# A change to a kernel

A Trainium2 kernel in Tile. Each change is traced through the code before it is run; then its result is given, and at the end why.

## The inputs

From the reference program:

~~~python
D_MODEL = 1024
BATCH = 1
SEQ = 256
DEPTH = 2
MEM_LEN = 256
HEAD_DIM = 64
LRU_WIDTH = 256
LRU_BLOCKS = 4
LRU_BLOCK = LRU_WIDTH // LRU_BLOCKS
CONV_WIDTH = 4
LRU_C = 8.0
FOX_HEADS = 8
FOX_WIDTH = FOX_HEADS * HEAD_DIM
RET_HEADS = 4
RET_WIDTH = RET_HEADS * HEAD_DIM
MIX_WIDTH = LRU_WIDTH + FOX_WIDTH + RET_WIDTH
SPLIT_SIZES = (LRU_WIDTH, LRU_WIDTH, FOX_WIDTH, FOX_WIDTH, FOX_WIDTH, FOX_HEADS, RET_WIDTH, RET_WIDTH, RET_WIDTH, RET_WIDTH)
IN_WIDTH = sum(SPLIT_SIZES)
CROSS_HEADS = 4
CROSS_HEAD_DIM = D_MODEL // CROSS_HEADS
D_FF = ((8 * D_MODEL + 3 * 256 - 1) // (3 * 256)) * 256
Q_BLOCK = 128
RET_CHUNK = 128
ROPE_THETA = 10000.0
EPS = 1e-6
NSA_HEADS = 8
NSA_KV_HEADS = 2
CMP_LEN = 32
CMP_STRIDE = 16
CMP_HIDDEN = 256
SLC_LEN = 64
SLC_TOPN = 16
NSA_WINDOW = 512
FORCE_SCORE = 1e4
SB_HEADS = 4
SWA_HEADS = 4
SWA_KV_HEADS = 2
SWA_WINDOW = 128
NUM_BUCKETS = 32
MAX_DISTANCE = 128
N_BIAS_HEADS = NSA_HEADS + SWA_HEADS
D_FF_2 = 2816
NORM_EPS = 1e-6
def setup_inputs(seed=0):
    out = dict(first_inputs(seed))
    for name, value in second_inputs(seed + 1).items():
        if name != "x":
            out[name + "_2"] = value
    return out
def setup_inputs(seed=0):
    import zlib
    import numpy as np
    out = dict(_drawn_inputs(seed))
    spreads = {}
    factors = {'post_mix_g': 2.709,
     'b_rg': 8.0,
     'b_ig': 8.0,
     'pre_cross_g': 3.152,
     'post_cross_g': 2.76,
     'pre_ffn_g': 2.673,
     'post_ffn_g': 3.909,
     'ffn1_norm_2': 8.0,
     'mix_norm_2': 8.0,
     'nsa_q_norm_2': 8.0,
     'nsa_k_norm_2': 8.0,
     'nsa_cmp_k_w1_2': 2.901,
     'nsa_cmp_k_w2_2': 2.865,
     'swa_q_norm_2': 8.0,
     'swa_k_norm_2': 8.0,
     'swa_sinks_2': 42.338,
     'ffn2_norm_2': 8.0}
    for name, (base, spread) in spreads.items():
        noise = np.random.default_rng([zlib.crc32(name.encode()), seed]).standard_normal(out[name].shape)
        drawn = base * np.exp(spread * noise) if base else spread * noise
        out[name] = __import__('jax').numpy.asarray(drawn.astype(out[name].dtype))
    for name, factor in factors.items():
        out[name] = (out[name] * factor).astype(out[name].dtype)
    return out
~~~

## The kernel

This version passes the check below. Parts that the changes do not touch are left out, as marked.

~~~python
import math
from contextlib import ExitStack
import concourse.bass as bass
import concourse.tile as tile
from concourse import mybir
from concourse._compat import with_exitstack
F32 = mybir.dt.float32
F32R = mybir.dt.float32r
BF16 = mybir.dt.bfloat16
I32 = mybir.dt.int32
AF = mybir.ActivationFunctionType
ALU = mybir.AluOpType
AX = mybir.AxisListType
PSUM = bass.MemoryType.PSUM
DRAM = bass.MemoryType.DRAM
DEPTH, D, S, P = 2, 1024, 256, 128
FF = 2816
EPS = 1e-6
NEG = -1e30
NPIECE = 6
# ... lines 21 to 37 left out
class Weights:
    def __init__(self, nc, ctx, tc):
        self.nc = nc
        self.raw_pool = ctx.enter_context(tc.tile_pool(name="w_raw", bufs=NRAW))
# ... lines 42 to 47 stand in the diff
            a = min(a_chunk, k1 - k)
            ci = len(self.chunks)
            self.chunks.append((ap[k * P : (k + a) * P, c0:c1].rearrange("(a p) n -> p a n", p=P), a, b))
            for j in range(0, a, a_piece):
                n = min(a_piece, a - j)
                self.pieces.append([ci, j, n, b, split, j + n >= a, None, list(range(k + j, k + j + n))])
    def start(self, n):
        self.raw = {}
        for _ in range(n):
# ... lines 57 to 66 left out
    def _make_upto(self, n):
        nc = self.nc
        n = min(n, len(self.pieces))
        while self.made < n:
            p = self.pieces[self.made]
            ci, j, a, b, split, last = p[:6]
            if ci >= self.loaded:
                return
            raw = self.raw[ci][:, j : j + a, :]
            if split:
                hi = self.pool.tile([P, PIECE], F32R, tag="hi", name=f"whi{self.made}")
                lo = self.pool.tile([P, PIECE], F32R, tag="lo", name=f"wlo{self.made}")
                flat = raw.rearrange("p a n -> p (a n)")
                nc.scalar.copy(hi[:, : a * b], flat)
                nc.vector.tensor_sub(lo[:, : a * b], flat, hi[:, : a * b].bitcast(F32))
                p[6] = (hi[:, : a * b].rearrange("p (a n) -> p a n", a=a), lo[:, : a * b].rearrange("p (a n) -> p a n", a=a))
                if last:
                    self.made += 1
                    del self.raw[ci]
                    self._load()
                    continue
            else:
                p[6] = (raw, None)
            self.made += 1
    def take(self):
        i = self.taken
        self.taken += 1
# ... lines 94 to 99 stand in the diff
        p = self.pieces[i]
        if not p[4] and p[5]:
# ... lines 102 to 108 stand in the diff
    def dump(name, ap):
        if dbg and name in dbg:
            nc.sync.dma_start(dbg[name], ap)
    ctx.enter_context(tc.manual_schedule())
    count = [0]
    def nm(s):
        count[0] += 1
        return f"{s}_{count[0]}"
    cpool = ctx.enter_context(tc.tile_pool(name="const", bufs=1))
    W = Weights(nc, ctx, tc)
    tpool = ctx.enter_context(tc.tile_pool(name="tpool", bufs=2))
    gpool = ctx.enter_context(tc.tile_pool(name="gpool", bufs=2))
# ... lines 121 to 134 stand in the diff
        hi = tpool.tile([P, 8, S], F32R, tag="thi", name=nm("thi"))
        lo = tpool.tile([P, 8, S], F32R, tag="tlo", name=nm("tlo"))
        return Split(hi, lo)
    def put(dst_hi, dst_lo, src, engine=None):
        nc.scalar.copy(dst_hi, src)
        nc.vector.tensor_sub(dst_lo, src, dst_hi.bitcast(F32))
    sides = []
    def side(gen):
        sides.append(gen)
    def pump(n=3):
        moved = False
        for g in list(sides[:n]):
            try:
                next(g)
            except StopIteration:
                sides.remove(g)
            moved = True
        return moved
    def need(T, kt, t):
        while (kt, t) not in T.ready:
# ... lines 155 to 159 left out
        nc.tensor.matmul(ps, xhi, whi, start=start, stop=False)
        nc.tensor.matmul(ps, xhi, wlo, start=False, stop=False)
        nc.tensor.matmul(ps, xlo, whi, start=False, stop=stop)
    def mm_nat(dst, T, t, piece, first, last):
        hi, lo, kts, _ = piece
# ... lines 165 to 172 left out
    def nat_blocks(T, blocks, skew=0):
        seq = []
        for n, mk, cb in blocks:
            seq += [(i, n, mk, cb, {}) if i == 0 else (i, n, mk, cb, None) for i in range(n)]
        state = {}
        cur = None
        items = []
        for i, n, mk, cb, st in seq:
            if st is not None:
                cur = {"dst": None, "mk": mk}
            items.append((i, n, cb, cur))
        def run(item, piece, t):
            i, n, cb, st = item
            if st["dst"] is None:
                st["dst"] = st["mk"]()
            mm_nat(st["dst"][0], T, t, piece, i == 0, i == n - 1)
            if t == 1 and i == n - 1 and cb:
                cb(st["dst"][1])
        held = []
        for k in range(min(skew, len(items))):
            piece = W.take()
            if k == skew - 1:
                need(T, 7, 1)
            run(items[k], piece, 0)
            held.append(piece)
        for k, piece in enumerate(held):
            run(items[k], piece, 1)
            W.done(piece[3])
            pump()
        for k in range(len(held), len(items)):
            piece = W.take()
            run(items[k], piece, 0)
            run(items[k], piece, 1)
            W.done(piece[3])
            pump()
# ... lines 208 to 210 left out
    def stat_block(T, npieces, ncb, cb, dst=None):
        a = dst if dst is not None else acc()
        for i in range(npieces):
            piece = W.take()
            hi, lo, kts, idx = piece
            for j, kt in enumerate(kts):
                need(T, kt, 0)
                need(T, kt, 1)
                for c in range(ncb):
                    ps = a[:, c * S : (c + 1) * S]
                    cs = slice(c * P, (c + 1) * P)
                    first, last = i == 0 and j == 0, i == npieces - 1 and j == len(kts) - 1
# ... lines 223 to 228 left out
    def out_rows(kt_of, npieces, tail, chain, early=False):
        accs = (acc(), acc())
        dst = lambda t, c, e: accs[t][:, c:e]
        held = []
        for i in range(npieces):
            hi, lo, kts, idx = W.take()
            T, base = kt_of(kts[0])
            piece = (hi, lo, [k - base for k in kts], idx)
            if i < npieces - tail:
                for t in (0, 1):
                    mm_nat(dst, T, t, piece, i == 0, False)
                W.done(idx)
                pump()
            else:
                mm_nat(dst, T, 0, piece, i == 0, i == npieces - 1)
# ... lines 244 to 274 stand in the diff
            if not early:
# ... lines 276 to 281 stand in the diff
        t = pool.tile([P, hi_ - lo_], F32, tag=f"c_{name}", name=nm(name), bufs=1)
        nc.sync.dma_start(t, cst[:, lo_:hi_])
        return t
    ident = const(cpool, "ident")
# ... lines 286 to 289 left out
    def bcast_row(pool, row, n, tag, bufs=None):
# ... lines 291 to 305 left out
        ps = aux()
# ... lines 307 to 314 left out
        def __init__(self, g_row, T=None):
# ... lines 316 to 358 left out
        for c0, c1 in FBLOCKS:
# ... lines 360 to 362 left out
    def ffn(T, chain_maker, n_fill):
        with tc.tile_pool(name=nm("ffn"), bufs=2) as fp:
# ... lines 365 to 367 left out
            hold = {}
            def gate_done(a):
# ... lines 370 to 395 left out
            for c0, c1 in FBLOCKS:
                n = c1 - c0
                np_ = 4 if n == 512 else 2
# ... lines 399 to 405 stand in the diff
        w = I["w_in"][l]
        for c0 in (1536, 2568):
            W.plan(w, c0, c0 + 512, 0, 8, 4, 2)
        W.plan(w, 2048, 2056, 0, 8, 8, 8)
        for c0 in (1024, 512, 0, 2056):
# ... lines 411 to 432 left out
    def mixer1(l, T, cos, sin, next_maker):
        with tc.tile_pool(name=nm("mix1"), bufs=2) as mp:
            one = lambda shape, tag, dt=F32: mp.tile(shape, dt, tag=tag, name=nm(tag), bufs=1)
# ... lines 436 to 493 left out
                    sc = mp.tile([P, 384], F32, tag="sc", name=nm("sc"))
# ... lines 495 to 610 left out
            def ret():
# ... lines 612 to 614 left out
                ry = one([P, 2, S], "thr")
                for t in (0, 1):
                    ps = aux()
                    for c in range(4):
# ... lines 619 to 625 stand in the diff
                    if i < 3:
                        decays.append(load_decay(i + 1))
                    if i >= 1:
                        h = i - 1
                        pv(ob.rearrange("p (t n) -> p t n", t=2)[:, :, h * 64 : h * 64 + 64], st.pop(h), rvg[:, :, h * 64 : h * 64 + 64])
                    if i < 4:
                        b, r = i // 2, (i % 2) * 64
                        rs = slice(r, r + 64)
# ... lines 634 to 685 left out
        ps = aux()
# ... lines 687 to 691 left out
    def pv(dst, w, v):
        nc.tensor.matmul(dst[:, 0, :], w[0], v[:, 0, :], start=True, stop=True)
        nc.tensor.matmul(dst[:, 1, :], w[1], v[:, 0, :], start=True, stop=False)
        nc.tensor.matmul(dst[:, 1, :], w[2], v[:, 1, :], start=False, stop=True)
    def plan_cross(l):
        plan_fill(units["cross", l])
        for c0 in range(0, D, 256):
# ... lines 699 to 751 left out
    def cross(l, T, next_maker):
        with tc.tile_pool(name=nm("cross"), bufs=2) as mp:
            def load_kv(h):
                out_ = []
                for kind in ("k", "v"):
                    t = mp.tile([P, 2, S], F32, tag=f"m{kind}", name=nm(f"m{kind}"))
                    nc.sync.dma_start(t.rearrange("p b n -> p (b n)"), kvd[l, kind][h])
# ... lines 759 to 764 stand in the diff
                if h < 3:
                    kv[h + 1] = load_kv(h + 1)
                ps = aux()
# ... lines 768 to 770 left out
                ngm, sums = sm(2, "ngm"), sm(2, "csum")
                nc.vector.tensor_reduce(ngm, ps.rearrange("p (t k) -> p t k", t=2), axis=AX.X, op=ALU.max, negate=True)
                pr = mp.tile([P, 2, S], F32, tag="cpr", name=nm("cpr"))
# ... lines 774 to 780 left out
                ps = aux()
                for t in (0, 1):
                    for c in (0, 1):
                        nc.tensor.transpose(ps[:, c * S + t * P : c * S + (t + 1) * P], pr[:, t, c * P : (c + 1) * P], ident)
# ... lines 785 to 791 stand in the diff
                ov = ob.rearrange("p (d q) -> p d q", d=2)
                put(O.hi[:, 2 * h : 2 * h + 2, :], O.lo[:, 2 * h : 2 * h + 2, :], ov)
                for kt in (2 * h, 2 * h + 1):
                    O.ready.add((kt, 0))
                    O.ready.add((kt, 1))
            def q_done(h):
                def f(a):
                    qT = mp.tile([P, 2, S], F32, tag="cqT", name=nm("cqT"))
                    nc.scalar.activation(qT.rearrange("p c q -> p (c q)"), a[:, :512], AF.Copy, scale=1.0 / 16)
                    side(head(h, qT))
                return f
# ... lines 803 to 809 stand in the diff
        pi_ = cpool.tile([P, 2], I32, tag="pos_i", name="pos_i")
        pf = cpool.tile([P, 2], F32, tag="pos_f", name="pos_f")
        nc.sync.dma_start(pi_, I["positions"][0].rearrange("(t p) -> p t", p=P))
        fr = const(cpool, "freq")
# ... lines 814 to 816 left out
        for dst, shift in ((sin, 0.0), (cos, 0.25)):
# ... lines 818 to 824 left out
            c1 = 6.28125
            c2 = float(int((TWO_PI - c1) * 2 ** 20)) / 2 ** 20
            for c in (c1, c2, TWO_PI - c1 - c2):
                nc.vector.scalar_tensor_tensor(a, n, -c, a, op0=ALU.mult, op1=ALU.add)
            if shift:
                nc.vector.tensor_scalar(a, a, TWO_PI * shift, None, op0=ALU.add)
# ... lines 831 to 895 stand in the diff
            wv = one([P, 2, P], "wv")
            vsw = one([P, 2, 2, P], "vsw")
            qT = one([P, 4, S], "qT")
            kT = one([P, 2, S], "kT")
            wqT = one([P, 2, S], "wqT")
            wkT = one([P, S], "wkT")
            gate = one([P, 2, 24], "gate")
# ... lines 903 to 906 left out
            nsnk = one([P, 4], "nsnk")
            nc.vector.tensor_scalar(nsnk, snk, -1.0, None, op0=ALU.mult)
            gd = lambda t_: t_.rearrange("p (a d) -> p a d", d=64)
            halves = lambda a: a.rearrange("p (t n) -> p t n", t=2)
            def load_bias(h):
# ... lines 912 to 919 stand in the diff
                return sc
            def scores(q, k, rs):
                ps = aux()
# ... lines 923 to 933 stand in the diff
            def svwq_done(a):
                v = halves(a)
                nc.scalar.copy(sv, v[:, :, :S])
                hold["wqk"] = w = t4()
                for t in (0, 1):
                    nc.scalar.copy(w[:, t * 384 : t * 384 + S].rearrange("p (r g d) -> p g r d", r=2, g=2),
                                   v[:, t, S:].rearrange("p (g r d) -> p g r d", g=2, r=2))
            def wkv_done(a):
                v = halves(a)
# ... lines 943 to 950 stand in the diff
                s12, r12 = sm(12, "s12"), sm(12, "r12")
                yield
                nc.vector.tensor_reduce(s12, gd(sq), axis=AX.X, op=ALU.add)
                rsqrt_eps(r12, s12, 1.0 / 64)
                nc.vector.tensor_tensor(gd(sq), gd(w), r12.unsqueeze(2).to_broadcast([P, 12, 64]), op=ALU.mult)
# ... lines 956 to 964 left out
                ngm, sums = mp.tile([P, 8], F32, tag="wng", name=nm("wng")), mp.tile([P, 8], F32, tag="wsm", name=nm("wsm"))
                bias = [load_bias(8)]
                st = {}
                for i in range(4 + 3):
# ... lines 969 to 985 stand in the diff
                                        snk.unsqueeze(2).to_broadcast([P, 4, 2]), op=ALU.add)
# ... lines 987 to 993 stand in the diff
                for t in (0, 1):
                    to_T(Y, halves(y)[:, t, :], t, 6, 2)
            def sqk_done(a):
# ... lines 997 to 1003 stand in the diff
                st = {}
                for i in range(4 + 3):
# ... lines 1006 to 1012 stand in the diff
                        z, s = st.pop(i - 2)
                        ps = aux()
# ... lines 1015 to 1019 left out
                        st["w", i - 2] = z
                    if i < 4:
                        b, rs = i // 2, slice((i % 2) * 64, (i % 2) * 64 + 64)
# ... lines 1023 to 1029 stand in the diff
                        nc.scalar.activation(s, z, AF.Abs)
                        nc.scalar.activation(s, s, AF.Exp, scale=-1.0)
                        nc.scalar.activation(s, s, AF.Ln, bias=1.0)
# ... lines 1033 to 1039 stand in the diff
            def nq_done(a):
                n = t4()
                nc.scalar.activation(n, a, AF.Square)
                s16, r16 = sm(16, "s16"), sm(16, "r16")
                nc.vector.tensor_reduce(s16, gd(n), axis=AX.X, op=ALU.add)
# ... lines 1045 to 1056 left out
            def nkv_done(a):
# ... lines 1058 to 1064 left out
                nc.vector.tensor_copy(vsw[:, 0], v[:, :, 384:])
            def nwin_done(a):
                v = halves(a)
                kk = hold["kk"]
                nc.vector.tensor_copy(kk[:, :, 1, :], v[:, :, :P])
# ... lines 1070 to 1075 stand in the diff
                yield
                pos = pcol(l, 20, 16)
                for k in (0, 1):
                    ps = aux()
                    for g in (0, 1):
                        for t in (0, 1):
                            nc.tensor.transpose(ps[:, g * S + t * P : g * S + (t + 1) * P], halves(d)[:, t, (2 * k + g) * P : (2 * k + g + 1) * P], ident)
                    for g in (0, 1):
                        for u in (0, 1):
                            rs = slice(u * 64, u * 64 + 64)
                            base = ps[rs, g * S + u : g * S + S]
                            win = bass.AP(tensor=base.tensor, offset=base.offset, ap=[list(base.ap[0]), [2, 16], [16, 15]])
                            nc.vector.tensor_tensor(blocks[rs, k, :, g * 15 : g * 15 + 15], win, pos[rs].unsqueeze(2).to_broadcast([64, 16, 15]), op=ALU.add)
                    yield
                hold["blocks_ready"] = True
            def compress_mm():
                while "blocks_ready" not in hold:
                    assert pump()
                for k in (0, 1):
                    ps = aux()
                    for i in (0, 1):
                        raw, _, kts, idx = W.take()
# ... lines 1098 to 1101 left out
                        W.done(idx)
                    hh, th = mp.tile([P, 2, 30], F32, tag="hh", name=nm("hh")), mp.tile([P, 2, 30], F32, tag="hth", name=nm("hth"))
                    v = ps[:, :60].rearrange("p (b m) -> p b m", b=2)
                    nc.scalar.activation(hh, v, AF.Copy, scale=0.5)
# ... lines 1106 to 1112 stand in the diff
                sq = t2()
                nc.scalar.activation(sq, kv, AF.Square)
                nc.vector.tensor_scalar(gate, gate, 0.5, 0.5, op0=ALU.mult, op1=ALU.add)
                yield
                s8, r8 = sm(8, "s8"), sm(8, "r8")
                nc.vector.tensor_reduce(s8, gd(sq), axis=AX.X, op=ALU.add)
                rsqrt_eps(r8, s8, 1.0 / 64)
                nc.vector.tensor_tensor(gd(kv), gd(kv), r8.unsqueeze(2).to_broadcast([P, 8, 64]), op=ALU.mult)
                yield
                ps = aux()
                for b in (0, 1):
                    for t in (0, 1):
# ... lines 1125 to 1171 stand in the diff
                    nc.tensor.matmul(ps[:, t * S : (t + 1) * S], pcT[:, t * P : (t + 1) * P], vbd[:, g * S : (g + 1) * S], start=True, stop=True)
                nc.vector.tensor_tensor(y, ps, y, op=ALU.add)
                yield
                for t in (0, 1):
# ... lines 1176 to 1183 stand in the diff
                kbd, vmask, valid = const(mp, "kbd"), const(mp, "vbd"), const(mp, "cvalid")
                bc = one([P, S], "bc")[:, :240]
                nc.sync.dma_start(bc, bcmp)
                hk, tk = hold["hid", 0]
                hv, tv = hold["hid", 1]
# ... lines 1189 to 1243 left out
                pcT = hold["pcT"] = one([P, S], "bc")
                nc.scalar.copy(pcT, ps[:, :S])
                yield
            th = []
            def gate_done(a):
# ... lines 1249 to 1260 stand in the diff
                dst = lambda t, c, e: accs[t][:, c:e]
                held = [W.take() for _ in range(n)]
                for t in (0, 1):
                    for i, (hi, lo, kts, idx) in enumerate(held):
                        mm_nat(dst, Y, t, (hi, lo, [kt0 + k for k in kts], idx), i == 0, i == n - 1)
                        if t == 1:
                            W.done(idx)
                            pump()
                    m = merged[t]
                    for c in (0, 1):
                        cs = slice(c * 512, (c + 1) * 512)
                        gt = halves(th[g0 + c])[:, t, :]
                        if first:
                            nc.vector.scalar_tensor_tensor(m[:, cs], gt, 1.0, accs[t][:, cs], op0=ALU.add, op1=ALU.mult)
                        else:
# ... lines 1276 to 1282 stand in the diff
            up(0, 4, 4, False)
            def merged_T(t):
                to_T(M, merged[t], t, 0, 4)
                yield
                to_T(M, merged[t][:, 512:], t, 4, 4)
# ... lines 1288 to 1294 stand in the diff
        return chain.next
    stop = upto if upto is not None else 10 ** 9
    units = {("mixer1", 0): 5, ("cross", 0): 3, ("ffn", 0): 1, ("next", 0): 1, ("mixer1", 1): 3, ("cross", 1): 3, ("ffn", 1): 0, ("next", 1): 0}
# ... lines 1298 to 1327 left out
    for _ in range(NRAW - 1):
# ... lines 1329 to 1339 left out
    if phases[0][0] == "mixer1":
        mem["pool"] = block1.enter_context(tc.tile_pool(name="mem", bufs=1))
# ... lines 1342 to 1348 stand in the diff
        elif ph == "cross":
            cur = cross(l, cur.T, maker(i))
        elif ph == "ffn":
# ... lines 1352 to 1360 stand in the diff
                cur = ffn(cur.T, maker(i), 0)
# ... lines 1362 to 1401 left out
    c32 = np.zeros((32, 863), np.float32)
    c32[bucket(rev), np.arange(383)] = 1.0
    c32[bucket(fwd), 383 + np.arange(480)] = 1.0
    um = np.zeros((12, 383), np.float32)
# ... lines 1406 to 1429 left out
    data = {name: _np.ascontiguousarray(inputs[name]) for name in _INS}
# ... lines 1431 to 1440 left out
~~~

## The check

Each version is built for the chip and then run in the instruction-level simulator with its race detector on. The run must end, and the outputs must be finite and agree with the reference within bounds. A version can fail by a data race, a semaphore race, a deadlock, NaN or inf, wrong values, a read of memory that it has not written, or a refusal by the build. The simulator fills memory that was never written with NaN and refuses most reads of bytes that still belong to an earlier tile. Tile gives a tile its slot at its first write; tiles of one tag take their slots in the order in which the code first writes them, while other ready work may be reordered; a deadlock over slots is found when the kernel is built. The race detector takes semaphore waits and drains, with what follows from them, as order. Queue order serves between TensorE's matmuls and transposes, except in the row-tile case below; on another engine it does not order a compute instruction's write after an earlier compute instruction's read, whatever the distance. It also counts as data races, when nothing orders them, two engines on one PSUM bank and 32-partition quadrant, reads included; two matmuls from different row tiles of one tiling mode into one bank and quadrant; and two Pool instructions in which different Q7 cores both read or both write the same 16 partitions, the cores being counted from each operand's start partition. A wait on an engine's compute instruction covers its earlier compute instructions. Most reads of SBUF or PSUM bytes last written under another tensor's name are refused, padding included.

## Change 1, to the kernel above

~~~diff
--- before.py
+++ after.py
@@ -42,6 +42,7 @@
         self.pool = ctx.enter_context(tc.tile_pool(name="w_split", bufs=NPIECE))
         self.chunks, self.pieces = [], []
         self.loaded = self.made = self.taken = self.done_n = 0
+        self.limit = None
     def plan(self, ap, c0, c1, k0, k1, a_chunk, a_piece, split=True):
         b = c1 - c0
         for k in range(k0, k1, a_chunk):
@@ -94,6 +95,12 @@
         self._make_upto(i + 1)
         assert self.made > i, "a piece is asked for before its buffers are free"
         return self.pieces[i][6] + (self.pieces[i][7], i)
+    def refill(self):
+        n = self.done_n + NPIECE - 1
+        self._make_upto(n if self.limit is None else min(n, self.limit))
+    def allow(self, n):
+        self.limit = None if n is None else self.made + n
+        self.refill()
     def done(self, i):
         assert i == self.done_n
         self.done_n += 1
@@ -102,7 +109,7 @@
             del self.raw[p[0]]
             self._load()
         p[6] = None
-        self._make_upto(self.done_n + NPIECE - 1)
+        self.refill()
 @with_exitstack
 def tile_two_blocks(ctx, tc, I, out, upto=None, dbg=None, start=0):
     nc = tc.nc
@@ -121,14 +128,14 @@
     small = ctx.enter_context(tc.tile_pool(name="small", bufs=4))
     ps_acc = ctx.enter_context(tc.tile_pool(name="ps_acc", bufs=2, space=PSUM))
     ps_aux = ctx.enter_context(tc.tile_pool(name="ps_aux", bufs=2, space=PSUM))
-    ps_o = ctx.enter_context(tc.tile_pool(name="ps_o", bufs=2, space=PSUM))
+    ps_o = ctx.enter_context(tc.tile_pool(name="ps_o", bufs=1, space=PSUM))
     dpool = ctx.enter_context(tc.tile_pool(name="dram", bufs=1, space=DRAM))
     def acc():
         return ps_acc.tile([P, 1024], F32, tag="acc", name=nm("acc"))
     def aux():
         return ps_aux.tile([P, 512], F32, tag="aux", name=nm("aux"))
-    def obank():
-        return ps_o.tile([P, 512], F32, tag="o", name=nm("o"))
+    def obank(tag="o0"):
+        return ps_o.tile([P, 512], F32, tag=tag, name=nm("o"))
     def sm(n, tag="sm"):
         return small.tile([P, n], F32, tag=f"{tag}{n}", name=nm(tag))
     def split_T():
@@ -244,31 +251,39 @@
                 held.append((T, piece, i))
         steps = chain.pre(0, accs[0])
         for T, piece, i in held:
-            next(steps, None)
+            W.allow(0)
+            more = next(steps, 0) is None
             if early and i == npieces - 1:
-                run_all(steps)
                 run_all(chain.tr(0))
             mm_nat(dst, T, 1, piece, i == 0, i == npieces - 1)
             W.done(piece[3])
-        run_all(steps)
+            if more:
+                W.allow(1)
         return accs[1]
     def run_all(gen):
         for _ in gen:
             pass
     def into_next(chain, y1, n, both, early=False):
         steps = chain.pre(1, y1)
+        W.allow(0)
+        next(steps, None)
+        W.allow(1)
         if both:
             for i, _ in enumerate(fill_steps(n)):
-                if i == 2:
+                if i == 1:
                     run_all(chain.tr(0))
+                W.allow(0)
                 next(steps, None)
+                W.allow(1 if i < 2 else None)
                 if i == 2 * n - 2:
                     run_all(chain.tr(1))
         elif n:
             for i, _ in enumerate(fill_steps(n)):
                 if i == 0:
                     run_all(chain.tr(0))
+                W.allow(0)
                 next(steps, None)
+                W.allow(1)
             run_all(steps)
             side(chain.tr(1))
         else:
@@ -276,6 +291,7 @@
                 run_all(chain.tr(0))
             run_all(steps)
             side(chain.tr(1))
+        W.allow(None)
     cst, c32d, prmd = I["c128"], I["c32"], I["prm"]
     def const(pool, name, dt=F32, tag=None):
         lo_, hi_ = C128[name]
@@ -399,7 +415,7 @@
                 blocks += [(np_, set_n(n), gate_done), (np_, dst_tiles, up_done(c0, n))]
             nat_blocks(T, blocks, skew=4)
             chain = chain_maker()
-            y1 = out_rows(lambda k: (A, 0), FF // P, 6, chain, not n_fill)
+            y1 = out_rows(lambda k: (A, 0), FF // P, 5, chain, not n_fill)
             into_next(chain, y1, n_fill, False, not n_fill)
         return chain.next
     def plan_mixer1(l):
@@ -619,7 +635,7 @@
                         nc.tensor.transpose(ps[:, c * P : (c + 1) * P], rot[:, t, c * P : (c + 1) * P], ident)
                     nc.scalar.copy(rqkT[:, :, t * P : (t + 1) * P], ps.rearrange("p (c q) -> p c q", c=4))
                     yield
-                ob = obank()
+                ob = obank("o1")
                 st = {}
                 decays = [load_decay(0)]
                 for i in range(4 + 1):
@@ -759,6 +775,8 @@
                     out_.append(t)
                 return out_
             kv = {0: load_kv(0)}
+            bias = (bias_rows, bias_squares)[l](mp)
+            side(bias)
             O = split_T()
             def head(h, qT):
                 kT, v = kv.pop(h)
@@ -785,7 +803,7 @@
                 pt = mp.tile([P, 2, S], F32, tag="cpt", name=nm("cpt"))
                 nc.scalar.copy(pt.rearrange("p c q -> p (c q)"), ps)
                 yield
-                ob = obank()
+                ob = obank(f"o{h % 2}")
                 for d in (0, 1):
                     for c in (0, 1):
                         nc.tensor.matmul(ob[:, d * S : (d + 1) * S], v[:, c, d * P : (d + 1) * P], pt[:, c, :], start=c == 0, stop=c == 1)
@@ -803,7 +821,9 @@
             for h in range(4):
                 stat_block(T, 2, 2, q_done(h))
             chain = next_maker()
-            y1 = out_rows(lambda k: (O, 0), 8, 6, chain)
+            while bias in sides:
+                pump()
+            y1 = out_rows(lambda k: (O, 0), 8, 5, chain)
             into_next(chain, y1, units["ffn", l], False)
         return chain.next
     def rotary_tables():
@@ -831,65 +851,78 @@
             nc.vector.tensor_scalar(a, a, math.pi, -math.pi, op0=ALU.min, op1=ALU.max)
             yield
             nc.scalar.activation(dst.rearrange("p t f -> p (t f)"), a, AF.Sin)
-    def bias_tables():
-        tiles = dpool.tile([12, P, S], F32, tag="btiles", name="btiles")
-        cmp_ = dpool.tile([P, 240], F32, tag="bcmp", name="bcmp")
-        ud = dpool.tile([12, 384], F32, tag="ud", name="ud")
-        with tc.tile_pool(name="bias", bufs=1) as bp:
-            c32 = bp.tile([32, 863], F32, name="c32s")
-            rb = bp.tile([32, 12], F32, name="rb")
-            um = bp.tile([12, 383], F32, name="um")
-            u = bp.tile([12, 384], F32, name="u")
-            for t, s_ in ((c32, c32d), (rb, I["rel_bias_2"]), (um, I["umask"])):
-                nc.sync.dma_start(t, s_)
-            anti, cmask = const(bp, "anti"), const(bp, "cmask")
+    btiles = dpool.tile([12, P, S], F32, tag="btiles", name="btiles")
+    bcmp = dpool.tile([P, 240], F32, tag="bcmp", name="bcmp")
+    ud = dpool.tile([12, 384], F32, tag="ud", name="ud")
+    def bias_rows(bp):
+        one = lambda shape, tag: bp.tile(shape, F32, tag=tag, name=nm(tag), bufs=1)
+        c32, rb, um, u = one([32, 863], "c32"), one([32, 12], "rb"), one([12, 383], "um"), one([12, 384], "u")
+        for t, s_ in ((c32, c32d), (rb, I["rel_bias_2"]), (um, I["umask"])):
+            nc.sync.dma_start(t, s_)
+        cmask = const(bp, "cmask")
+        nc.gpsimd.memset(u[:, 383:], 0.0)
+        for _ in range(3):
+            yield
+        ps = aux()
+        nc.tensor.matmul(ps[:12, :383], rb, c32[:, :383], start=True, stop=True)
+        nc.vector.tensor_tensor(u[:, :383], ps[:12, :383], um, op=ALU.add)
+        nc.sync.dma_start(ud, u)
+        yield
+        ps = aux()
+        for t in (0, 1):
+            for n in range(15):
+                off = 383 + 255 + t * P - 31 - 16 * n
+                o = (t * 15 + n) * 8
+                nc.tensor.matmul(ps[:, o : o + 8], c32[:, off : off + P], rb[:, :8], start=True, stop=True)
+        bc = one([P, 2, 4, 2, 15], "bc")
+        for t in (0, 1):
+            nc.vector.tensor_tensor(bc[:, t], ps[:, t * 120 : (t + 1) * 120].rearrange("p (n g r) -> p r g n", g=2, r=4),
+                                    cmask[:, t * 15 : (t + 1) * 15].unsqueeze(1).unsqueeze(1).to_broadcast([P, 4, 2, 15]), op=ALU.add)
+        nc.sync.dma_start(bcmp, bc.rearrange("p t r g n -> p (t r g n)"))
+    def bias_squares(bp):
+        anti = const(bp, "anti")
+        hks = []
+        def load(h):
+            hk = bp.tile([P, 2, S], F32, tag="hk", name=nm("hk"))
+            nc.sync.dma_start(hk, bass.AP(tensor=ud.tensor, offset=ud.offset + h * 384, ap=[[1, P], [384, 2], [1, S]]))
+            hks.append(hk)
+        load(0)
+        for h in range(0, 12, 2):
+            if h + 2 < 12:
+                load(h + 2)
+            yield
             ps = aux()
-            nc.tensor.matmul(ps[:12, :383], rb, c32[:, :383], start=True, stop=True)
-            nc.gpsimd.memset(u[:, 383:], 0.0)
-            nc.vector.tensor_tensor(u[:, :383], ps[:12, :383], um, op=ALU.add)
-            nc.sync.dma_start(ud, u)
-            ps = aux()
-            for t in (0, 1):
-                for n in range(15):
-                    off = 383 + 255 + t * P - 31 - 16 * n
-                    o = (t * 15 + n) * 8
-                    nc.tensor.matmul(ps[:, o : o + 8], c32[:, off : off + P], rb[:, :8], start=True, stop=True)
-            bc = bp.tile([P, 2, 4, 2, 15], F32, name="bc")
-            for t in (0, 1):
-                nc.vector.tensor_tensor(bc[:, t], ps[:, t * 120 : (t + 1) * 120].rearrange("p (n g r) -> p r g n", g=2, r=4),
-                                        cmask[:, t * 15 : (t + 1) * 15].unsqueeze(1).unsqueeze(1).to_broadcast([P, 4, 2, 15]), op=ALU.add)
-            nc.sync.dma_start(cmp_, bc.rearrange("p t r g n -> p (t r g n)"))
-            hk = bp.tile([P, 12, S], F32, name="hk")
-            nc.sync.dma_start(hk, bass.AP(tensor=ud.tensor, offset=ud.offset, ap=[[1, P], [384, 12], [1, S]]))
-            for h in range(0, 12, 2):
-                ps = aux()
-                nc.tensor.matmul(ps, anti, hk[:, h : h + 2, :].rearrange("p h k -> p (h k)"), start=True, stop=True)
-                bt = bp.tile([P, 2, S], F32, tag="bt", name=nm("bt"), bufs=2)
-                nc.vector.tensor_copy(bt.rearrange("p h k -> p (h k)"), ps)
-                nc.sync.dma_start(tiles[h : h + 2].rearrange("h p k -> p h k"), bt)
-        return tiles, cmp_
+            nc.tensor.matmul(ps, anti, hks.pop(0).rearrange("p h k -> p (h k)"), start=True, stop=True)
+            bt = bp.tile([P, 2, S], F32, tag="bts", name=nm("bts"))
+            nc.scalar.copy(bt.rearrange("p h k -> p (h k)"), ps)
+            nc.sync.dma_start(btiles[h : h + 2].rearrange("h p k -> p h k"), bt)
     def plan_mixer2(l):
         w = I["w_in_2"][l]
-        W.plan(w, 1816, 2328, 0, 8, 4, 2)
-        W.plan(w, 2328, 2584, 0, 8, 8, 4)
-        for c0 in (1304, 0, 512):
-            W.plan(w, c0, c0 + 512, 0, 8, 4, 2)
-        W.plan(w, 1024, 1304, 0, 8, 4, 2)
-        for n, k, br in (("sb", 2, 1), ("swa", 2, 2), ("nsa", 4, 0)):
-            for c0 in (0, 512):
-                c1 = 2584 + br * D + c0
-                W.plan(w, c1, c1 + 512, 0, 8, 4, 2)
-                if n == "sb" and c0 == 0:
-                    for kv in ("k", "v"):
-                        W.plan(I[f"nsa_cmp_{kv}_w1_2"][l], 0, 256, 0, 16, 8, 8, split=False)
-            W.plan(I[f"w_up_{n}_2"][l], 0, D, 0, k, 2, 1)
+        nat = lambda c0, n: W.plan(w, c0, c0 + n, 0, 8, 4 if n > 256 else 8, 2 if n > 256 else 4)
+        up = lambda n, k: W.plan(I[f"w_up_{n}_2"][l], 0, D, 0, k, 2, 1)
+        gates = lambda b: [nat(2584 + b * D + c, 512) for c in (0, 512)]
+        nat(0, 512)
+        nat(512, 512)
+        nat(1024, 280)
+        nat(1304, 512)
+        for kv in ("k", "v"):
+            W.plan(I[f"nsa_cmp_{kv}_w1_2"][l], 0, 256, 0, 16, 8, 8, split=False)
+        nat(1816, 512)
+        nat(2328, 256)
+        gates(1)
+        gates(2)
+        up("sb", 2)
+        up("swa", 2)
+        gates(0)
+        up("nsa", 4)
         W.plan(I["w_out_2"][l], 0, D, 0, 8, 2, 1)
     def mixer2(l, T, next_maker):
         with tc.tile_pool(name=nm("mix2"), bufs=2) as mp:
             one = lambda shape, tag, dt=F32: mp.tile(shape, dt, tag=tag, name=nm(tag), bufs=1)
-            t4 = lambda: mp.tile([P, 1024], F32, tag="t4", name=nm("t4"), bufs=4)
+            t4 = lambda: mp.tile([P, 1024], F32, tag="t4", name=nm("t4"), bufs=6)
             t2 = lambda: mp.tile([P, 512], F32, tag="t2", name=nm("t2"), bufs=2)
-            r3 = lambda: mp.tile([P, 384], F32, tag="r3", name=nm("r3"), bufs=5)
+            r3 = {"n": lambda: mp.tile([P, 384], F32, tag="rn", name=nm("rn"), bufs=5),
+                  "s": lambda: mp.tile([P, 384], F32, tag="rs", name=nm("rs"), bufs=6)}
             Y = split_T()
             qn, kn, swq, swk = (pcol(l, 16 + i) for i in range(4))
             sv = one([P, 2, S], "sv")
@@ -912,8 +945,8 @@
                 t = mp.tile([P, S], F32, tag="bt", name=nm("bt"))
                 nc.sync.dma_start(t, btiles[h])
                 return t
-            def probs(ps, bias, sum_, ngm, first=1e38):
-                sc = r3()
+            def probs(ring, ps, bias, sum_, ngm, first=1e38):
+                sc = r3[ring]()
                 for t, (c0, c1, b) in enumerate(((0, P, bias[:, P:]), (P, 384, bias))):
                     nc.vector.tensor_tensor_reduce(sc[:, c0:c1], ps[:, c0:c1], b, -1.0, first, ALU.add, ALU.min, ngm[:, t : t + 1])
                     nc.scalar.activation(sc[:, c0:c1], sc[:, c0:c1], AF.Exp, bias=ngm[:, t : t + 1], scale=-1.0, accum_out=sum_[:, t : t + 1])
@@ -923,11 +956,11 @@
                 nc.tensor.matmul(ps[:, :P], q[rs, :P], k[rs, :P], start=True, stop=True)
                 nc.tensor.matmul(ps[:, P:384], q[rs, P:], k[rs, :], start=True, stop=True)
                 return ps
-            def turned(pr):
+            def turned(ring, pr):
                 ps = aux()
                 for c in range(3):
                     nc.tensor.transpose(ps[:, c * P : (c + 1) * P], pr[:, c * P : (c + 1) * P], ident)
-                w = r3()
+                w = r3[ring]()
                 nc.scalar.copy(w, ps[:, :384])
                 return w[:, :P], w[:, P : 2 * P], w[:, 2 * P :]
             hold = {}
@@ -943,8 +976,10 @@
                 w = hold["wqk"]
                 nc.vector.tensor_copy(w[:, :768].rearrange("p (t n) -> p t n", t=2)[:, :, S:], v[:, :, :P])
                 nc.vector.tensor_copy(wv, v[:, :, P:S])
-                side(swa())
+                hold["wqk_ready"] = True
             def swa():
+                while "wqk_ready" not in hold:
+                    yield
                 w = hold["wqk"][:, :768]
                 sq = t4()[:, :768]
                 nc.scalar.activation(sq, w, AF.Square)
@@ -969,17 +1004,17 @@
                     if i >= 3:
                         h = i - 3
                         if h == 0:
-                            ob = obank()
+                            ob = obank("o1")
                         g = h // 2
                         pv(halves(ob)[:, :, h * 64 : (h + 1) * 64], st.pop(("T", h)), wv[:, :, g * 64 : (g + 1) * 64])
                     if 0 <= i - 2 < 4:
-                        st["T", i - 2] = turned(st.pop(i - 2))
+                        st["T", i - 2] = turned("s", st.pop(i - 2))
                     if i < 4:
                         if i < 3:
                             bias.append(load_bias(9 + i))
                         g, r = i // 2, i % 2
                         ps = scores(wqT[:, r, :], wkT, slice(g * 64, g * 64 + 64))
-                        st[i] = probs(ps, bias.pop(0), sums[:, 2 * i : 2 * i + 2], ngm[:, 2 * i : 2 * i + 2], nsnk[:, i : i + 1])
+                        st[i] = probs("s", ps, bias.pop(0), sums[:, 2 * i : 2 * i + 2], ngm[:, 2 * i : 2 * i + 2], nsnk[:, i : i + 1])
                     yield
                 e8 = sm(8, "e8")
                 nc.vector.tensor_tensor(e8.rearrange("p (h t) -> p h t", t=2), ngm.rearrange("p (h t) -> p h t", t=2),
@@ -987,7 +1022,7 @@
                 nc.scalar.activation(e8, e8, AF.Exp)
                 nc.vector.tensor_add(e8, e8, sums)
                 nc.vector.reciprocal(e8, e8)
-                y = t2()
+                y = one([P, 512], "ys")
                 for t in (0, 1):
                     nc.vector.tensor_tensor(gd(halves(y)[:, t]), gd(halves(ob)[:, t]), e8.rearrange("p (h t) -> p h t", t=2)[:, :, t : t + 1].to_broadcast([P, 4, 64]), op=ALU.mult)
                 yield
@@ -997,7 +1032,10 @@
                 hold["sqk"] = w = t4()
                 nc.scalar.activation(w[:, :512], a[:, :512], AF.Copy, scale=0.125)
                 nc.vector.tensor_copy(w[:, 512:], a[:, 512:])
-                side(sb())
+                side(both())
+            def both():
+                yield from sb()
+                yield from swa()
             def sb():
                 w = hold["sqk"].rearrange("p (c q) -> p c q", c=4)
                 yield
@@ -1006,7 +1044,7 @@
                     if i >= 3:
                         h = i - 3
                         if h == 0:
-                            ob = obank()
+                            ob = obank("o1")
                         wt = st.pop(("w", h))
                         pv(halves(ob)[:, :, h * 64 : (h + 1) * 64], (wt[:, :P], wt[:, P : 2 * P], wt[:, 2 * P :]), sv[:, :, h * 64 : (h + 1) * 64])
                     if 0 <= i - 2 < 4:
@@ -1023,7 +1061,7 @@
                         ps = aux()
                         nc.tensor.matmul(ps[:, :S], w[rs, 2 + b, :P], w[rs, b, :], start=True, stop=True)
                         nc.tensor.matmul(ps[:, S:384], w[rs, 2 + b, P:], w[rs, b, P:], start=True, stop=True)
-                        z, s = r3(), r3()
+                        z, s = r3["s"](), r3["s"]()
                         nc.scalar.copy(z[:, P:S], ps[:, P:S])
                         for c in (0, S):
                             nc.vector.tensor_tensor(z[:, c : c + P], ps[:, c : c + P], strict, op=ALU.add)
@@ -1033,7 +1071,7 @@
                         nc.vector.scalar_tensor_tensor(s, z, 0.0, s, op0=ALU.max, op1=ALU.add)
                         st[i] = (z, s)
                     yield
-                y = t2()
+                y = one([P, 512], "ys")
                 nc.scalar.copy(y, ob)
                 for t in (0, 1):
                     to_T(Y, halves(y)[:, t, :], t, 4, 2)
@@ -1070,6 +1108,7 @@
                 nc.scalar.copy(vsw[:, 1], v[:, :, P:S])
                 nc.scalar.activation(gate, v[:, :, S : S + 24], AF.Tanh, scale=0.5)
                 side(nsa())
+                side(compress_blocks())
             def compress_blocks():
                 d = hold["dup"]
                 blocks = hold["blocks"] = t4()[:, :960].rearrange("p (k j m) -> p k j m", k=2, j=16)
@@ -1106,7 +1145,7 @@
                     nc.scalar.activation(th, hh, AF.Tanh)
                     hold["hid", k] = (hh, th)
                     pump()
-                hold["hid_ready"] = True
+                side(compress_attention())
             def nsa():
                 kk = hold["kk"]
                 kv = kk.rearrange("p t b n -> p (t b n)")
@@ -1125,47 +1164,44 @@
                         nc.tensor.transpose(ps[:, b * S + t * P : b * S + (t + 1) * P], kk[:, t, b, :], ident)
                 nc.vector.tensor_scalar(kT, halves(ps), kn, None, op0=ALU.mult)
                 yield
-                yield from compress_blocks()
                 sums = mp.tile([P, 2, 2, 8], F32, tag="nsm", name=nm("nsm"), bufs=1)
-                units = [(g, r, b) for g in (0, 1) for r in range(4) for b in (0, 1)]
-                bias = {0: load_bias(0)}
-                st, obs = {}, {}
+                units = [(g, b, r) for g in (0, 1) for b in (0, 1) for r in range(4)]
                 n = len(units)
+                bias = [load_bias(0)]
+                st = {}
                 for i in range(n + 3):
                     if i >= 3:
-                        g, r, b = units[i - 3]
+                        g, b, r = units[i - 3]
                         if r == 0:
-                            obs[b] = obank()
-                        pv(halves(obs[b])[:, :, r * 64 : (r + 1) * 64], st.pop(("T", i - 3)), vsw[:, b, :, g * 64 : (g + 1) * 64])
-                        if r == 3 and b == 1:
-                            if g == 0:
-                                yield from compress_attention()
-                            yield from group_out(g, obs, sums)
+                            ob = obank("o0")
+                        pv(halves(ob)[:, :, r * 64 : (r + 1) * 64], st.pop(("T", i - 3)), vsw[:, b, :, g * 64 : (g + 1) * 64])
+                        if r == 3:
+                            branch_out(g, b, ob, sums)
                     if 0 <= i - 2 < n:
-                        st["T", i - 2] = turned(st.pop(i - 2))
+                        st["T", i - 2] = turned("n", st.pop(i - 2))
                     if i < n:
-                        g, r, b = units[i]
-                        h = g * 4 + r
-                        if b == 0 and h + 1 < 8:
-                            bias[h + 1] = load_bias(h + 1)
+                        g, b, r = units[i]
+                        if i + 1 < n:
+                            bias.append(load_bias(units[i + 1][0] * 4 + units[i + 1][2]))
                         ps = scores(qT[:, r, :], kT[:, b, :], slice(g * 64, g * 64 + 64))
-                        st[i] = probs(ps, bias[h], sums[:, b, :, h], sm(2, "ngm"))
-                        if b == 1:
-                            del bias[h]
+                        st[i] = probs("n", ps, bias.pop(0), sums[:, b, :, g * 4 + r], sm(2, "ngm"))
                     yield
-            def group_out(g, obs, sums):
-                c = mp.tile([P, 2, 2, 4], F32, tag="co", name=nm("co"))
-                nc.vector.reciprocal(c, sums[:, :, :, 4 * g : 4 * g + 4])
-                for b in (0, 1):
-                    nc.vector.tensor_tensor(c[:, b], c[:, b], gate[:, :, 8 * (b + 1) + 4 * g : 8 * (b + 1) + 4 * g + 4], op=ALU.mult)
-                ys = []
-                for b in (0, 1):
-                    y = t2()
-                    nc.vector.tensor_tensor(gd(y), gd(obs[b]), c[:, b].rearrange("p t r -> p (t r)").unsqueeze(2).to_broadcast([P, 8, 64]), op=ALU.mult)
-                    ys.append(y)
-                y = ys[0]
-                nc.gpsimd.tensor_tensor(y, y, ys[1], op=ALU.add)
-                yield
+                    if i >= 3 and units[i - 3][1:] == (1, 3):
+                        while "pcT" not in hold:
+                            yield
+                        yield from group_out(units[i - 3][0])
+            def branch_out(g, b, ob, sums):
+                c = mp.tile([P, 2, 4], F32, tag="co", name=nm("co"))
+                nc.vector.reciprocal(c, sums[:, b, :, 4 * g : 4 * g + 4])
+                nc.vector.tensor_tensor(c, c, gate[:, :, 8 * (b + 1) + 4 * g : 8 * (b + 1) + 4 * g + 4], op=ALU.mult)
+                y = t2()
+                nc.vector.tensor_tensor(gd(y), gd(ob), c.rearrange("p t r -> p (t r)").unsqueeze(2).to_broadcast([P, 8, 64]), op=ALU.mult)
+                if b == 0:
+                    hold["y"] = y
+                else:
+                    nc.gpsimd.tensor_tensor(hold["y"], hold["y"], y, op=ALU.add)
+            def group_out(g):
+                y = hold["y"]
                 ps = aux()
                 pcT, vbd = hold["pcT"], hold["vbd"]
                 for t in (0, 1):
@@ -1176,8 +1212,6 @@
                     to_T(Y, halves(y)[:, t, :], t, 2 * g, 2)
                     yield
             def compress_attention():
-                while "hid_ready" not in hold:
-                    yield
                 w2 = [one([P, 2, 64], f"w2{k}") for k in (0, 1)]
                 for k, n in ((0, "k"), (1, "v")):
                     nc.sync.dma_start(w2[k], I[f"nsa_cmp_{n}_w2_2"][l].rearrange("(b p) d -> p b d", p=P))
@@ -1249,12 +1283,10 @@
                 w = t4()
                 nc.scalar.activation(w, a, AF.Tanh, scale=0.5)
                 th.append(w)
-            nat_blocks(T, [(4, dst_tiles, svwq_done), (2, dst_tiles, wkv_done)], skew=4)
+            nat_blocks(T, [(4, dst_tiles, nq_done), (4, dst_tiles, nkv_done), (4, dst_tiles, nwin_done)], skew=4)
             stat_block(T, 4, 4, sqk_done)
-            nat_blocks(T, [(4, dst_tiles, nq_done), (4, dst_tiles, nkv_done), (4, dst_tiles, nwin_done)])
-            nat_blocks(T, [(4, dst_tiles, gate_done)])
             compress_mm()
-            nat_blocks(T, [(4, dst_tiles, gate_done)])
+            nat_blocks(T, [(4, dst_tiles, svwq_done), (2, dst_tiles, wkv_done)] + [(4, dst_tiles, gate_done)] * 4)
             merged = [gpool.tile([P, D], F32, tag="h", name=nm("merged")) for _ in (0, 1)]
             def up(kt0, n, g0, first):
                 accs = (acc(), acc())
@@ -1276,7 +1308,6 @@
                             nc.vector.scalar_tensor_tensor(gt, gt, 1.0, accs[t][:, cs], op0=ALU.add, op1=ALU.mult)
                             nc.vector.tensor_add(m[:, cs], m[:, cs], gt)
             up(4, 2, 0, True)
-            nat_blocks(T, [(4, dst_tiles, gate_done)] * 2)
             up(6, 2, 2, False)
             nat_blocks(T, [(4, dst_tiles, gate_done)] * 2)
             M = split_T()
@@ -1288,7 +1319,7 @@
             for t in (0, 1):
                 side(merged_T(t))
             chain = next_maker()
-            y1 = out_rows(lambda k: (M, 0), 8, 6, chain, True)
+            y1 = out_rows(lambda k: (M, 0), 8, 5, chain, True)
             into_next(chain, y1, 0, False, True)
             dump("Y", Y.hi.bitcast(F32))
             dump("M2", merged[0])
@@ -1342,7 +1373,6 @@
         mem["T"] = Split(mem["pool"].tile([P, 8, S], F32R, tag="mhi", name="mhi"), mem["pool"].tile([P, 8, S], F32R, tag="mlo", name="mlo"))
         side(rotary_tables())
         side(memory_norm())
-    tables = []
     for i, (ph, l) in enumerate(phases):
         if ph == "mixer1":
             cur = mixer1(l, cur.T, cos, sin, maker(i)).next
@@ -1352,9 +1382,6 @@
             cur = ffn(cur.T, maker(i), units["next", l])
         else:
             block1.close()
-            if not tables:
-                tables += bias_tables()
-                btiles, bcmp = tables
             if ph == "mixer2":
                 cur = mixer2(l, cur.T, maker(i))
             else:
~~~

### Trace

1. Hunks in diff order.
 - `Weights`: `limit`, `refill`, `allow` cap how far split pieces are made ahead.
 - PSUM: `ps_o` goes from one tag with two slots to tags `o0` and `o1` with one slot each.
 - `out_rows` and `into_next`: two `run_all(steps)` go, `allow` calls come in, and `tr(0)` moves to `i == 1`.
 - `ffn`, `cross`, `mixer2`: tail 6 becomes 5.
 - `ret` takes `o1`; `cross` heads alternate `o0`/`o1`.
 - Bias tables become generators run in `cross` 0 and 1, passing data through DRAM tiles `ud`, `bcmp`, `btiles`.
 - `plan_mixer2` and the take order are rearranged.
 - `t4` has 6 slots; `r3` splits into `rn` (5) and `rs` (6); `ys` is new.
 - `nsa` is reordered to (g, b, r), and the compression runs as separate sides.

2. Piece order against plan.
 - `nat(0,512)`, `nat(512,512)`, `nat(1024,280)` give 4 pieces each, for `nq_done`, `nkv_done`, `nwin_done`.
 - `nat(1304,512)` gives 4 for `stat_block(T, 4, 4, sqk_done)`.
 - Compression: 16 rows in pieces of 8, two for each of k and v.
 - `nat(1816,512)` gives 4 and `nat(2328,256)` gives 2.
 - `gates(1)` and `gates(2)` give four blocks of 4, matching `[(4, dst_tiles, gate_done)] * 4`.
 - Then `up("sb",2)`, `up("swa",2)`, `gates(0)`, `up("nsa",4)` and 8 output rows.
 - `up(4,2,0)` reads `th[0..1]` (branch 1) and `up(6,2,2)` reads `th[2..3]` (branch 2). The columns are the old ones. The largest split piece is 2*512 = 4*256 = 1024 elements, as before. This closes.

3. Can the new limit starve `take`? `take` calls `self._make_upto(i + 1)` directly, past the limit. With 8 pieces and tail 5, three are done; holding pieces 3 to 7 needs `made` = 8 = `done_n` + 5, one under six slots. `allow(0)` sets `limit = made`, so nothing is made; `allow(1)` permits one if `done_n + 5` also does. A limit left by an exhausted `steps` is replaced in `into_next`, which ends with `W.allow(None)`. No starvation.

4. Is `pre(0)` finished without `run_all(steps)`? Its body is left out. The old `both` branch called `next(steps)` once per fill step and ran `tr(1)` at `i == 2 * n - 2`. `plan_cross` uses `units["cross", l]` = 3, so if that is the n passed after mixer 1, `tr(1)` followed 5 nexts without a `run_all`. A tail of 5 gives 5 nexts, the fifth before `run_all(chain.tr(0))`. This agrees with the old bound. In `into_next`, `pre(1)` gets one more next than before. Mixer 1's own tail is left out and cannot be decided.

5. PSUM budget and holders. `acc` is 2 x 4 KiB (4 banks), `aux` 2, `o0` and `o1` 2: eight, the whole memory by the Trainium skill's PSUM page. In `nsa`, `ob = obank("o0")` is taken at r = 0 (i = 3, 7, 11, 15); `branch_out` reads it at r = 3 (i = 6, 10, 14, 18), always before the next first write. `sb` and `swa` both use `o1`, but `both()` runs them in series and `sb` copies `ob` out before `swa`'s first pv. Cross heads h and h+2 share a tag; h's `put` precedes the later pv in generator order unless two such heads run together, and then h is still the earlier. Closed for the printed users.

6. Rings.
 - `rn`: iteration i allocates T(i-2), then sc(i). Five allocations after sc(i) comes T(i+1), at iteration i+3; sc(i) is last read at i+2. Five after T(i-2) comes sc(i+2); its reader is at i+1.
 - `rs` in `sb`: z0 s0 z1 s1 z2 s2 fill six; z3 and s3 at i = 3 need two slots: s0 is last read at i = 2, and z0's pv is issued earlier in that iteration. `swa` follows in series.
 No cycle.

7. `bt` has two slots, now shared by overlapping `nsa` and `swa`. Is there a deadlock? Suppose `nsa` holds b13 unread and `swa` has loaded c0. The load of c1 waits for c0 or b13. c0's reader, the `tensor_tensor_reduce` in `probs`, is on VectorE and needs neither c1 nor a later load; b13's reader likewise needs only b13 and scores. The sync queue waits while VectorE advances, and b14 then takes its turn in tag order. It costs time and forms no cycle.

8. `t4`. Counted as if all were live together near the end, `wqk`, `swa`'s `sq`, and th0 to th3 make six. Is `sqk` still alive? `sb` reads it last at i = 3, its fifth step. The two pumps of `compress_mm` and the three before `svwq_done` supply five even when none falls earlier; the gates' pumps come after. `dup` ends with `compress_blocks` and `blocks` with `compress_mm`. Six fits. Whether the left-out part of `compress_attention` takes a `t4` is not visible.

9. `t2` has two slots. `hold["y"]` lives from i = 6 until `group_out`; the second `y` is free after the GpSimd add, which is emitted at once in `branch_out`. `compress_attention` may now run while `hold["y"]` is held; lines 1189 to 1243 are left out, so its use of `t2` cannot be settled. The tails of `sb` and `swa` moved off `t2` to `ys`, where `swa`'s write follows `sb`'s transposes.

10. Python-side waits. `pump` advances three sides. After `nwin_done` come `nsa`, `compress_blocks`, `both`; once `compress_blocks` ends, `compress_attention` is third. `nsa` may spin on `"pcT"` and `swa` on `"wqk_ready"`, yet the third still advances. `while bias in sides: pump()` ends because no cross generator waits for another. No endless loop is visible.

11. Bias data. `u[:, 383:]` is set by `memset` and `u[:, :383]` by VectorE, so all 384 columns exist before `nc.sync.dma_start(ud, u)`. The read in `cross` 1 reaches 127 + 255 = 382 within a row, and two rows from h = 10 end at row 11. `ud` keeps one name from write to read. `bcmp` gets 2*4*2*15 = 240 columns. Squares at h = 0, 2, ..., 10 write all twelve `btiles` before `out_rows` of cross 1, ahead of mixer 2. `hks.pop(0)` precedes the load that needs its slot. The ScalarE copy reads fp32 PSUM into SBUF, which is legal. The 30 start matmuls each clear the bank's bits but never accumulate, so by the skill's PSUM page the data stay.

12. New operands. `c` is [P,2,4], flattened to 8 against `gd(ob)` of [P,8,64]; column t*256 + r*64 agrees with `halves(ob)[:, :, r*64]`. GpSimd touches only SBUF. `sums` for (b, g) is complete at r = 3, since scores lead pv by three iterations. `group_out(0)` writes Y tiles 0 and 1, `group_out(1)` 2 and 3.

13. Space: mixer 2 grows by 8192 (`t4`), 9216 (`rn` and `rs`) and 2048 (`ys`) bytes per partition. The total cannot be formed because `NRAW` and other tiles are left out.

14. Weighing. No printed line yields a certain fault. The open risks are `t2` against the unseen compression, SBUF space in mixer 2, and the step count of `pre`. The riskiest new access is `swa`'s use of `o1` and `rs` beside `nsa`, closed by `yield from sb()` then `yield from swa()` and by the separate rings. A pass is forecast.

Verdict before the run: it passes the check (chance of passing: 77 in 100).

### Result

The version read memory that it had not written, or went out of bounds.

~~~text
RuntimeError: Attempt to read data for sbuf tensor sv_767_9159 (id: 1345) accessed memory that's potentially conflicting with
  - ahi_709_7801 (line 381, id: 1153)
~~~

## Trying a fix

The message says that a read of `sv_767_9159` meets bytes last written as `ahi_709_7801`, so this mixer had not yet written `sv`. Only `svwq_done` writes it. The change puts that block after `compress_mm`, while `sqk_done` already starts `both()`. `sb` reaches its first `pv`, which reads `sv`, on its fifth step. The two pumps in `compress_mm` and the three after the first pieces of the `svwq_done` block supply five steps before that callback. `swa` waits for `"wqk_ready"`; `sb` waits for nothing. The repair has to order `svwq_done` before the first `pv`. A wait at h = 0 keeps the new piece order and the early scores. The other printed inputs checked, `wv`, `vsw` and `gate`, are written before their sides start or behind a flag.

~~~diff
--- before.py
+++ after.py
@@ -1045,4 +1045,6 @@
                         h = i - 3
                         if h == 0:
+                            while "wqk" not in hold:
+                                yield
                             ob = obank("o1")
                         wt = st.pop(("w", h))
~~~

`svwq_done` emits the copy into `sv` before it sets `hold["wqk"]`, so every `pv` of `sb` now follows it. The paused `sb` holds five of the six `rs` slots, but `swa` starts only after `sb`. `sqk` lives until the pump after `svwq_done`, before the first gate tile, so six `t4` slots should still do. Other sides keep advancing. The remaining risk is a later fault in mixer 2 or `compress_attention` that the first one hid. Chance of passing: 80 in 100.

The patched version passed the check.

The run confirms that the wait cures the fault in the simulator; the patched version was not run on a chip. The new piece order and the early scores stay. The wait stands before the whole of iteration i = 3, so the other work of that iteration, such as the score matmuls of head 3, which do not read `sv`, is also issued only after `svwq_done`. Only the first `pv` needed to be held back. The run does not test the wait's place against one at the start of `sb`. The printed lines show no other place to mend.

## Why change 1 failed

The rule that decides the case is the check's: most reads of bytes last written under another tensor's name are refused, this matmul's read of `sv` among them. Before the change, `svwq_done` ran before `stat_block(T, 4, 4, sqk_done)`, so its copy stood ahead of every step of `sb`.

By the code a chip would be harmed too (not run): Tile tracks dependencies in issue order, so no wait on the later write could exist, and the matmul would multiply old bytes.

The trace in hindsight. Step 8 had the fault in hand and passed over it. It counted that "The two pumps of `compress_mm` and the three before `svwq_done` supply five", used this as good news for freeing `sqk`, and never asked what else the fifth step of `sb` reads. Its own count, which is right, already showed the fault. Step 2 set the new block order against the plan and the `th` tiles only, not against the other tiles that the callbacks write. Step 10 looked at Python waits for endless loops and saw that `swa` has one on `"wqk_ready"`, but not that `sb` has none for `sv`. Step 14 named `o1` and `rs` as the riskiest accesses and missed `sv`; its sentence "No printed line yields a certain fault" is false, since the printed pumps and callbacks suffice to show the early read.

The open points that the trace listed (`t2`, space, the steps of `pre`) were doubts, not claimed second faults, and the patched version passed with those lines unchanged.

To carry over. When blocks with callbacks are reordered beside generators advanced by a pump, list for each generator step every tile it reads and count the pumps up to the callback that writes it. A read that is issued before that write is a fault. The order of the code can rule it out, or a flag that is set after the write and on which the reader waits.
